# A change to a kernel

A Trainium2 kernel in raw Bass. Each change is traced through the code before it is run; then its result is given, and at the end why.

## The inputs

From the reference program:

~~~python
D_MODEL = 1024
BATCH = 1
SEQ = 512
DEPTH = 1
HEAD_DIM = 128
HEADS_PER_GROUP = 4
ATTN_GROUPS = ((128, 1), (512, 4), (2048, 16))
N_ATTN_GROUPS = len(ATTN_GROUPS)
ATTN_HEADS = HEADS_PER_GROUP * N_ATTN_GROUPS
ATTN_QK_WIDTH = ATTN_HEADS * HEAD_DIM
ATTN_OUT_WIDTH = HEADS_PER_GROUP * HEAD_DIM
BLOCK = 128
ROPE_THETA = 500000.0
ROPE_DIM = HEAD_DIM // 4
SSM_WIDTH = 512
SSM_GROUP = 16
SSM_GROUPS = SSM_WIDTH // SSM_GROUP
SSM_STATE = 64
DT_MIN = 0.001
DT_MAX = 0.1
D_FF = -(-8 * D_MODEL // (3 * 256)) * 256
PLE_DIM = 256
EPS = 1e-6
IN_WIDTH = 3 * ATTN_QK_WIDTH + SSM_WIDTH + 2 * D_MODEL
D_RNN = 1280
RNN_BLOCK = 64
N_RNN_BLOCKS = D_RNN // RNN_BLOCK
CONV_WIDTH = 4
LRU_C = 8.0
N_HEADS_MLA = 16
QK_NOPE = 64
QK_ROPE = 32
V_HEAD = 64
Q_LORA = 384
KV_LORA = 256
ROPE_THETA_2 = 10000.0
Q_BLOCK = 128
D_FF_2 = 2816
FFN_CONV = 3
D_IN = D_RNN + Q_LORA + KV_LORA + QK_ROPE + 2 * D_MODEL
_drawn_inputs = setup_inputs
def setup_inputs(seed=0):
    out = dict(first_inputs(seed))
    for name, value in second_inputs(seed + 1).items():
        if name != "x":
            out[name + "_2"] = value
    return out
def setup_inputs(seed=0):
    import zlib
    import numpy as np
    out = dict(_drawn_inputs(seed))
    spreads = {}
    factors = {'g_mix': 4.196,
     'a_re': 64.0,
     'a_im': 3.316,
     'log_dt': 3.399,
     'b_re': 4.681,
     'b_im': 4.644,
     'c_re': 4.599,
     'c_im': 4.662,
     'b_ada_2': 3.9,
     'norm1_g_2': 8.0,
     'conv_b_2': 7.179,
     'b_gate_a_2': 64.0,
     'b_gate_x_2': 59.294,
     'q_norm_g_2': 8.0,
     'w_uq_2': 2.888,
     'kv_norm_g_2': 8.0,
     'norm2_g_2': 8.0,
     'ffn_conv_b_2': 34.467,
     'final_g_2': 7.57}
    for name, (base, spread) in spreads.items():
        noise = np.random.default_rng([zlib.crc32(name.encode()), seed]).standard_normal(out[name].shape)
        drawn = base * np.exp(spread * noise) if base else spread * noise
        out[name] = __import__('jax').numpy.asarray(drawn.astype(out[name].dtype))
    for name, factor in factors.items():
        out[name] = (out[name] * factor).astype(out[name].dtype)
    return out
~~~

## The kernel

This version passes the check below. Parts that the changes do not touch are left out, as marked.

~~~python
import math
from contextlib import ExitStack
import numpy as np
import concourse.bass as bass
from concourse import mybir
F32 = mybir.dt.float32
F32R = mybir.dt.float32r
BF16 = mybir.dt.bfloat16
I32 = mybir.dt.int32
ALU = mybir.AluOpType
ACT = mybir.ActivationFunctionType
AX = mybir.AxisListType.X
ADD, SUB, MUL, MAX, MIN = ALU.add, ALU.subtract, ALU.mult, ALU.max, ALU.min
T = 512
CB = 8
W = CB * 128
NRAW, NHL = 4, 3
# ... lines 18 to 54 left out
class Counts:
# ... lines 56 to 63 left out
    def sig(self, kind, *key, by=1):
        name = SHARED.get(kind, kind)
        n = self.total.get(name, 0) + by
        self.total[name] = n
        if (kind,) + key in self.value:
            raise ValueError(f"{kind} {key} twice")
        self.value[(kind,) + key] = n
        return self.sem(kind), by
    def at(self, kind, *key):
        if self.known is None:
            return self.sem(kind), 1
        return self.sem(kind), self.known[(kind,) + key]
# ... lines 76 to 84 left out
XG, RBS = [(22, 23), (24, 25), (26, 27), (28, 29), (67, 68), (69, 70), (71, 72), (73, 74)], 66
N1 = [(2 * k, 2 * k + 1) for k in range(8)]
# ... lines 87 to 90 left out
LOW, HIGH, BB, CCP, PP, BL, CP, TT, BT, U4 = 30, 31, 32, 33, 34, (35, 36), 37, 40, (41, 42), 43
ER, EI, RW, DEC, BREP = 44, 45, 46, 47, (75, 76)
GR, GI, W1, W2, W3, H1, H2, Y4 = 48, 49, 50, 26, 27, 28, 29, 27
QT, KT, VT, VN, PT_, PR = (51, 54), (52, 55), (53, 56), (57, 58), (61, 62), (59, 60)
O = [[63 + 4 * g + h for h in range(4)] for g in range(3)]
AT = [(O[1][h], O[2][h]) for h in range(4)]
RN, RW2, SW = 77, 78, (46, 79)
ROWS = ((20, 21, 78), (58, 51, 52))
# ... lines 99 to 106 left out
CR, WADA, PART, POS2 = 20, (22, 24, 26), 28, 29
# ... lines 108 to 113 left out
QL, KL = [(49, 50), (30, 31), (72, 73)], [(32, 33), (47, 48)]
# ... lines 115 to 119 left out
QM, KM, PM, PTM, RM = (70, 71), (75, 78), 34, ((24, 25, 26, 27), (28, 29, 39, 40)), (79, 74)
GR2 = [66, 65, 64, 63, 62, 70, 71, 75]
ACTS2 = [(42 + 2 * m, 43 + 2 * m) for m in range(11)]
XS = [(20, 21), (22, 23), (24, 25), (26, 27), (28, 29), (42, 43), (44, 45), (46, 47)]
# ... lines 124 to 131 stand in the diff
def perm(ap, d):
    return ap if d == 1 else ap.rearrange("p (r l) -> p l r", r=d)
def nat(ap, d):
    return ap if d == 1 else ap.rearrange("p (l r) -> p l r", r=d)
def program(nc, blocks, wst, xT, pT, small, consts, pos1, pos2, cT, wadaT, bcmp, ccmp, gblk, spare, spare2, us, ys, shd, out):
    ctx = ExitStack()
    with ctx:
        def sb(name, shape, dt=F32):
            return ctx.enter_context(nc.sbuf_tensor(name, shape, dt))
        raw = sb("raw", [128, NRAW * W])
        whi = sb("whi", [128, NHL * W], F32R)
        wlo = sb("wlo", [128, NHL * W], F32R)
# ... lines 144 to 158 left out
        B = [ctx.enter_context(nc.psum_tensor(f"bank{i}", [128, 512], F32))[:, :] for i in range(8)]
        counts = Counts(nc, ctx)
        sig, at = counts.sig, counts.at
        def now(kind):
            return counts.sem(kind), counts.total[kind]
        def F(i, n=1):
            return tf[i] if n == 1 else wide[i]
        def R(i):
            return tr[i]
# ... lines 168 to 171 left out
        first, done = {}, {}
        def made(name, m):
            return at("blk", done[name, m])
        def chunk_at(name, m):
            return first.get((name, m), 0) // CB
        def on_pool(c):
            return first.get(("uq", 0), 10 ** 6) // CB <= c <= first.get(("pm", 2), 0) // CB
        def lo_at(c):
            return at("log" if on_pool(c) else "lov", c)
        M_PREV, M_DIAG, M_BLK, M_LAST, FAR = 0, 128, 256, 896, 3.0e38
        def score_parts(g, part):
# ... lines 183 to 188 stand in the diff
        def tensor(e):
            count = [0]
            def blk(name, k, m, bank, hi, lo, start, stop):
                n = count[0]
                count[0] += 1
                c = n // CB
                if n == 0:
                    e.wait_ge(*at("lo_a"))
                elif n % CB == 0 or n == 4:
                    e.wait_ge(*lo_at(c))
                blocks[n:n + 1] = [(name, k, m[1] if type(m) is tuple else m)]
                first.setdefault((name, m), n)
# ... lines 201 to 204 left out
                e.matmul(bank, wlo[:, o:o + 128], hi, start=False, stop=stop).then_inc(*sig("blk", n))
            def proj(name, m, bank, ops, ks=None, k0=0, need=None):
                for k in range(len(ops)) if ks is None else ks:
                    if need:
                        e.wait_ge(*at("oplo", need, k))
                    hi, lo = ops[k]
                    blk(name, k0 + k, m, bank, R(hi), R(lo), k == 0, k == len(ops) - 1)
            def proj2(a, ma, ba, b, mb, bb, ops, need, k0=0):
                for k in range(len(ops)):
                    proj(a, ma, ba, ops, [k], k0, need)
                    proj(b, mb, bb, ops, [k], k0)
            def total(name, acc, bank, last=7):
                e.wait_ge(*at("acc", name, last))
# ... lines 218 to 238 left out
            def turn(bank, tile, n, kind, *key):
                for c in range(n):
                    ins = e.transpose(bank[:, c * 128:(c + 1) * 128], F(tile)[:, c * 128:(c + 1) * 128], ident[:, :])
                ins.then_inc(*sig(kind, *key))
# ... lines 243 to 245 left out
            for k in range(8):
                e.wait_ge(*at("oplo", "xg", k))
                for j in range(4):
                    proj("in", 36 + j, B[4 + j], XG, [k])
                if k == 5:
# ... lines 251 to 261 stand in the diff
                bank = B[2 + part]
# ... lines 263 to 271 stand in the diff
                ins.then_inc(*sig("sc", b, part))
# ... lines 273 to 279 stand in the diff
                    elif n < 2:
                        src, keys = p0[:, n * 128:(2 * n + 1) * 128], [0] if n == 0 else [0, 1]
# ... lines 282 to 294 stand in the diff
                e.wait_ge(*at("cp", j))
# ... lines 296 to 301 stand in the diff
                        o = 640 * c + 160 * k
                        ins = e.matmul(B[7][:, k * 128:(k + 1) * 128], b0, F(CP, 3)[:, o:o + 128], start=c == 0, stop=c == 1)
                ins.then_inc(*sig("direct", j))
            def ssm_b(j):
                e.wait_ge(*at("bT", j, 1))
                e.wait_ge(*at("u4", j, 3))
                for c in range(2):
                    for k in range(4):
                        ks = slice(k * 128, (k + 1) * 128)
                        ins = e.matmul(B[5 + c][:, ks], F(BT[c])[:, ks], F(U4)[:, ks], start=True, stop=True)
                ins.then_inc(*sig("bu", j))
            def ssm_c(j):
                e.wait_ge(*at("T", j, 3))
                e.wait_ge(*at("state", j))
                for k in range(4):
                    ks, o = slice(k * 128, (k + 1) * 128), 160 * k + 32
                    e.matmul(B[7][:, ks], F(TT)[:, ks], F(U4)[:, ks], start=True, stop=False)
                    e.matmul(B[7][:, ks], F(CP, 3)[:, o:o + 128], F(H1)[:, ks], start=False, stop=False)
                    ins = e.matmul(B[7][:, ks], F(CP, 3)[:, 640 + o:768 + o], F(H2)[:, ks], start=False, stop=True)
                ins.then_inc(*sig("c", j))
            def rows(kind, g):
                bank = B[2 + g]
# ... lines 324 to 330 stand in the diff
                    ins = e.transpose(bank[0:4, n * 128:(n + 1) * 128], stat[:, c0:c0 + 4], ident[:, :])
                ins.then_inc(*sig("rows", kind, g))
            def share(h):
                if h == 0:
                    e.wait_ge(*at("wts"))
                    e.wait_ge(*at("sel_r"))
                for g in range(3):
# ... lines 338 to 400 stand in the diff
            def bank(*freed_by):
                e.wait_ge(*at(*freed[-4]))
# ... lines 403 to 405 left out
            proj2("ap", 0, ba, "ap", 1, bb, AT, "at")
# ... lines 407 to 441 left out
            def gate_rnn(i):
# ... lines 443 to 447 left out
                for c in range(2):
                    for x in range(2):
                        of, to = slice(64 * x, 64 * x + 64), slice(64 * (x ^ c), 64 * (x ^ c) + 64)
# ... lines 451 to 486 left out
            for hf in range(2):
                bs = []
                for k in range(2):
# ... lines 490 to 499 left out
                    hi, lo = KL[k]
# ... lines 501 to 734 left out
        def scalar(e):
            ready = [0]
            def prep(b):
                for c in range(ready[0], min(b // CB + 3, NCHUNK)):
                    e.wait_ge(*at("w%d" % (c % NRAW), c))
                    if c >= NHL:
                        e.wait_ge(*at("blk", CB * (c - NHL + 1) - 1))
                    e.activation(whi[:, c % NHL * W:(c % NHL + 1) * W], raw[:, c % NRAW * W:(c % NRAW + 1) * W],
                                 ACT.Copy).then_inc(*sig("hi", c))
                    ready[0] = c + 1
            def start_of(name, m):
                prep(first.get((name, m), 0))
# ... lines 747 to 772 left out
            def halves(name, n, w, ops, k0=0):
                for k in range(k0, n):
                    e.wait_ge(*at("w", name, k))
                    e.activation(R(ops[k][0]), F(w[k % len(w)]), ACT.Copy).then_inc(*sig("ophi", name, k))
# ... lines 777 to 781 left out
            def u_raw(j):
                e.wait_ge(*made("in", 36 + j))
                e.activation(F(U[j]).rearrange("p (r c) -> p c r", r=4), B[4 + j].rearrange("p (c r) -> p c r", r=4),
                             ACT.Copy).then_inc(*sig("u_raw", j))
            halves("n1", 8, (62, 63, 65), N1)
            def rope_table():
                e.wait_ge(*at("oplo", "n1", 7))
                e.activation(F(RBS).rearrange("p (r c) -> p c r", r=4), B[3].rearrange("p (c r) -> p c r", r=4),
                             ACT.Copy).then_inc(*sig("rb_sb"))
                e.wait_ge(*at("ang1", 0))
                e.activation(F(RS1), F(43), ACT.Sin).then_inc(*sig("sin", 1))
                e.wait_ge(*at("ang1", 1))
                e.activation(F(RC1), F(44), ACT.Sin).then_inc(*sig("cos", 1))
            def exps(b, part):
                g = b % 3
                h = b // 3
                e.wait_ge(*at("neg", b, part))
                for n, o, w in score_parts(g, part):
                    c, m = ST_D + g * 16 + n * 4 + h, ST_M + g * 16 + n * 4 + h
                    ins = e.activation(F(PR[part])[:, o:o + w], B[2 + part][:, o:o + w], ACT.Exp, scale=-1.0,
                                       bias=stat[:, m:m + 1], accum_out=stat[:, c:c + 1])
                ins.then_inc(*sig("p", b, part))
            def gate(j):
                e.wait_ge(*made("in", 40 + j))
                e.activation(F(GATE[j]), B[j % 2 if j < 15 else 4], ACT.Copy if j < 7 else ACT.Sigmoid).then_inc(*sig("gate", j))
            def rows(kind, g):
                e.wait_ge(*at("rows", kind, g))
                d = DIL[g]
                src = B[2 + g][0:4, :]
                src = src if d == 1 else src.rearrange("p (r l) -> p l r", r=d)
                e.activation(nat(F(ROWS[kind][g])[0:4, :], d), src, ACT.Copy).then_inc(*sig("rows_sb", kind, g))
            def attn_hi(h):
                e.wait_ge(*at("at_sum", h))
                e.activation(R(AT[h][0]), F(O[0][h]), ACT.Copy).then_inc(*sig("ophi", "at", h))
            def ssm_b(j):
                for c in range(2):
                    e.wait_ge(*at("bTp", j, c))
                    e.activation(F(BT[c]), B[5 + c], ACT.Copy).then_inc(*sig("bT", j, c))
            def ssm_again(j):
                e.wait_ge(*at("bl", j))
                for c in range(2):
                    src = F(BL[c]).rearrange("p (k r c) -> p k r c", k=4, r=4)[:, :, 0:1, :].to_broadcast([128, 4, 4, 32])
                    e.activation(F(BREP[c]).rearrange("p (k r c) -> p k r c", k=4, r=4), src, ACT.Copy).then_inc(
                        *sig("brep", j, c))
            def ssm_direct(j):
                e.wait_ge(*at("direct", j))
                t, b7 = (x.rearrange("p (k c) -> p k c", k=4) for x in (F(TT), B[7]))
                for r in range(4):
                    rs, o = slice(32 * r, 32 * r + 32), 32 * (3 - r)
                    e.activation(t[rs, :, o:128], b7[rs, :, 0:128 - o], ACT.Copy).then_inc(*sig("T", j, r))
# ... lines 832 to 861 stand in the diff
                        e.activation(F(ROWS[0][g])[0:4, :], F(ROWS[0][g])[0:4, :], ACT.Exp, scale=-1.0).then_inc(*sig("rex", g))
# ... lines 863 to 885 stand in the diff
                if a == 15:
                    attn_hi(0)
# ... lines 888 to 921 stand in the diff
                        e.activation(F(GATE[j]), F(GATE[j]), ACT.Sigmoid).then_inc(*sig("gsig", j))
                if a == 15:
                    attn_hi(1)
            prep(first.get(("in", 55), 0))
            gate(14)
            prep(first.get(("ap", 0), 0))
            gate(15)
            for m in range(2, 8):
                start_of("ap", m)
                if m == 2:
# ... lines 932 to 935 left out
                    for y in range(4):
                        e.wait_ge(*at("gelu", y))
                        e.activation(R(Y_OP[y][0]), F(U[y]), ACT.Copy).then_inc(*sig("ophi", "y", y))
            for m in range(8):
                start_of("gb", m)
                if m:
                    e.wait_ge(*at("mg", m - 1))
                    e.activation(R(N1[m - 1][0]), F(GATE[m - 1]), ACT.Copy).then_inc(*sig("ophi", "mg", m - 1))
                start_of("ga", m)
                e.wait_ge(*made("gb", m))
# ... lines 946 to 949 left out
            e.activation(R(N1[7][0]), F(GATE[7]), ACT.Copy).then_inc(*sig("ophi", "mg", 7))
            prep(first.get(("out", 0), 0) + 8)
            for k in range(2):
                e.wait_ge(*at("pT%d" % k))
                e.activation(R(P_OP[k][0]), F(P_RAW[k]), ACT.Copy).then_inc(*sig("ophi", "pl", k))
# ... lines 955 to 959 left out
            for m in range(8):
                start_of("pp", m)
                e.wait_ge(*made("pp", m))
# ... lines 963 to 973 left out
            for hf in range(2):
                for m in range(11 * hf, 11 * hf + 11):
                    if m:
                        start_of("fg", m)
                    if m % 11:
                        e.wait_ge(*at("fu_ev", m - 1))
                        e.activation(R(ACTS[(m - 1) % 11][0]), F(SILU[(m - 1) % 3]), ACT.Copy).then_inc(*sig("ophi", "fa", m - 1))
# ... lines 981 to 1034 left out
            def lru_sigmoids(i):
# ... lines 1036 to 1038 left out
                for x in range(2):
                    to, of = slice(64 * x, 64 * x + 64), slice(64 - 64 * x, 128 - 64 * x)
# ... lines 1041 to 1125 left out
            def q_copy(h):
                e.wait_ge(*made("uq", h // 2))
                pair(h, QM, B[0], "mq", 1.0)
            def k_copy(h):
                e.wait_ge(*made("uk", h // 2))
                pair(h, KM, B[1], "km", SC2)
# ... lines 1132 to 1280 left out
        def vector(e):
            ready = [0]
            def prep(b):
                for c in range(ready[0], min(b // CB + 3, NCHUNK)):
                    ready[0] = c + 1
                    if not on_pool(c):
                        h = c % NHL * W
                        e.wait_ge(*at("hi", c))
                        e.tensor_tensor(wlo[:, h:h + W], raw[:, c % NRAW * W:(c % NRAW + 1) * W], whi[:, h:h + W].bitcast(F32),
                                        SUB).then_inc(*sig("lov", c))
            def start_of(name, m):
                prep(first.get((name, m), 0))
# ... lines 1293 to 1302 left out
                e.tensor_scalar(stat[:, so:so + 4], bank[:, 0:4], 1.0 / width, 1e-6, MUL, ADD).then_inc(*sig("var", name))
# ... lines 1304 to 1322 left out
            def modulated(name, rb, w, ops, so, sh, ahead, amid=3):
                for k in range(9):
# ... lines 1325 to 1331 left out
                    if k:
                        hi, lo = ops[k - 1]
# ... lines 1334 to 1337 left out
            def sincos(kind, src, tmp):
# ... lines 1339 to 1342 left out
                e.tensor_scalar(src, src, PI_IN, -PI_IN, MIN, MAX).then_inc(*sig(kind, 0))
                e.wait_ge(*at(kind, 0))
                then(e.tensor_scalar(tmp, src, HALF_PI, 2 * math.pi, ALU.is_gt, MUL))
                then(e.scalar_tensor_tensor(out=tmp, in0=src, scalar=HALF_PI, in1=tmp, op0=ADD, op1=SUB))
                e.tensor_scalar(tmp, tmp, PI_IN, -PI_IN, MIN, MAX).then_inc(*sig(kind, 1))
# ... lines 1348 to 1355 left out
            e.tensor_tensor(wlo[:, 0:512], raw[:, 0:512], whi[:, 0:512].bitcast(F32), SUB).then_inc(*sig("lo_a"))
            for k in range(8):
                hi, lo = XG[k]
# ... lines 1359 to 1361 left out
                if k == 0:
                    e.wait_ge(*at("hi", 0))
                    e.tensor_tensor(wlo[:, 512:W], raw[:, 512:W], whi[:, 512:W].bitcast(F32), SUB).then_inc(*sig("lov", 0))
# ... lines 1365 to 1387 left out
            diagonal("n1", ST_1, 60)
            prep(3 * CB)
            scaled("n1", 8, X_RAW, lambda k: col("g_mix", k), B[3], (62, 63, 65), N1)
            prep(5 * CB)
# ... lines 1392 to 1395 left out
            e.wait_ge(*at("cst"))
            e.memset(maskb[:, 384:768], 0.0)
# ... lines 1398 to 1404 stand in the diff
            def decay():
                for _ in range(8):
# ... lines 1407 to 1425 left out
            def inputs():
# ... lines 1427 to 1438 left out
            def step_powers():
# ... lines 1440 to 1456 left out
            def rope(a):
                d = DIL[a % 3]
                n, w = F(RN)[0:64, :], F(RW2)[0:64, :]
                e.wait_ge(*at("k_sb", a))
                if a:
                    e.wait_ge(*at("ropek", a - 1))
# ... lines 1463 to 1469 left out
            def top(b, part):
                h, g = b // 3, b % 3
                bank = B[2 + part]
                e.wait_ge(*at("sc", b, part))
                for n, o, w in score_parts(g, part):
                    c = ST_M + g * 16 + n * 4 + h
                    mo = M_PREV if w == 256 else M_BLK if g == 2 else M_DIAG
                    ins = e.tensor_tensor_reduce(bank[:, o:o + w], bank[:, o:o + w], maskb[:, mo:mo + w], -SCALE, FAR, ADD, MIN,
                                                 stat[:, c:c + 1])
                ins.then_inc(*sig("neg", b, part))
# ... lines 1480 to 1493 left out
            def ssm_scan(j):
                e.tensor_tensor_scan(F(W1), F(DEC), F(GR), 0.0, MUL, ADD)
                e.tensor_tensor_scan(F(W2), F(DEC), F(GI), 0.0, MUL, ADD).then_inc(*sig("scan", j))
            def ssm_y(j):
                e.wait_ge(*at("yj%d" % j, 3))
                e.scalar_tensor_tensor(out=F(YJ[j]), in0=F(U[j]), scalar=col("dskip", j), in1=F(YJ[j]), op0=MUL, op1=ADD).then_inc(
                    *sig("yt", j))
            def relative():
                m0, m1, m2 = (F(s)[0:4, :] for s in ROWS[0])
# ... lines 1503 to 1509 left out
            def weights():
# ... lines 1511 to 1524 left out
                for g in range(3):
                    ins = e.tensor_copy(R(SHARE[g])[0:4, :], F(ROWS[0][g])[0:4, :])
                then(ins)
                for g in range(3):
                    ins = e.tensor_tensor(R(SHARE[g])[32:36, :], F(ROWS[0][g])[0:4, :], R(SHARE[g])[0:4, :].bitcast(F32), SUB)
                ins.then_inc(*sig("wts"))
            def combine(h):
                for g in range(3):
                    e.wait_ge(*at("bc", h, g))
                    e.tensor_tensor(F(O[g][h]), F(O[g][h]), B[2 + g], MUL).then_inc(*sig("omul", h, g))
                e.wait_ge(*at("omul", h, 1))
# ... lines 1536 to 1556 stand in the diff
                    weights()
                if a == 15:
                    combine(0)
                if a == 16:
                    combine(3)
# ... lines 1562 to 1590 stand in the diff
                    combine(2)
                    low("at", 0, F(O[0][0]), *AT[0])
                if a == 16:
                    low("at", 3, F(O[0][3]), *AT[3])
            prep(first.get(("in", 55), 0))
            prep(first.get(("ap", 0), 0) + 8)
            for m in range(8):
# ... lines 1598 to 1601 left out
                e.wait_ge(*(at("gsig", m) if m < 7 else at("gate", 7)))
                e.wait_ge(*made("ap", m))
                e.tensor_tensor(F(GATE[m]), F(GATE[m]), B[m % 4], MUL).then_inc(*sig("ap", m))
            for m in range(8):
# ... lines 1606 to 1611 left out
                e.wait_ge(*made("ga", m))
# ... lines 1613 to 1620 left out
            for m in range(8):
# ... lines 1622 to 1624 left out
                e.wait_ge(*made("out", m))
# ... lines 1626 to 1671 left out
            def ada(m):
# ... lines 1673 to 1678 left out
                to = F(PART)[:, m:m + 1] if m < 48 else stat[:, 187 + m:188 + m]
# ... lines 1680 to 1683 left out
                e.scalar_tensor_tensor(out=scl[:, S_N1:S_N1 + 8], in0=mod[:, 8:16], scalar=1.0, in1=col("n1", 0, 8), op0=ADD, op1=MUL)
# ... lines 1685 to 1739 left out
            def raw_lo(name, k, ops, so):
                hi, lo = ops[k]
# ... lines 1742 to 1763 left out
            e.tensor_scalar(stat[:, ST_R12:ST_R12 + 4], B[4][:, 0:4], 1.0 / 1024, 1e-12, MUL, ADD).then_inc(*sig("var", "r12"))
# ... lines 1765 to 1900 left out
            def mrope(h):
                to = slice(64, 96) if h % 2 == 0 else slice(0, 32)
# ... lines 1903 to 2049 left out
        def gpsimd(e):
            ready = [0]
            def prep(b):
                for c in range(ready[0], min(b // CB + 3, NCHUNK)):
                    ready[0] = c + 1
                    if on_pool(c):
                        h = c % NHL * W
                        e.wait_ge(*at("hi", c))
                        e.tensor_tensor(wlo[:, h:h + W], raw[:, c % NRAW * W:(c % NRAW + 1) * W], whi[:, h:h + W].bitcast(F32),
                                        SUB).then_inc(*sig("log", c))
            def start_of(name, m):
                prep(first.get((name, m), 0))
# ... lines 2062 to 2149 left out
            def ssm_cp(j):
                dst = [F(CP, 3)[:, 640 * c:640 * c + 640].rearrange("p (k n c) -> p k n c", k=4, n=5) for c in range(2)]
                src = [half(F(CCP), 0), half(F(CCP), 1)]
# ... lines 2153 to 2237 left out
        def sync(e):
            ready = [0]
            def chunks(n):
                for c in range(ready[0], min(n, NCHUNK)):
                    ready[0] = c + 1
                    if c >= NRAW:
                        e.wait_ge(*lo_at(c - NRAW))
                    e.dma_start(raw[:, c % NRAW * W:(c % NRAW + 1) * W], wst[c]).then_inc(*sig("w%d" % (c % NRAW), c, by=16))
            def until(name, m):
                chunks(chunk_at(name, m) + 6)
            e.dma_start(sm[:, :], small[:, :]).then_inc(*sig("small", by=16))
            e.dma_start(raw[:, 0:512], wst[0][:, 0:512]).then_inc(*sig("sp0", "w", by=16))
            for k in range(8):
                e.dma_start(F(X_RAW[k]), xT[k]).then_inc(*sig("io%d" % k, 0, by=16))
                if k == 0:
                    e.dma_start(raw[:, 512:W], wst[0][:, 512:W]).then_inc(*sig("w0", 0, by=16))
# ... lines 2254 to 2256 left out
            e.dma_start(ident[:, :], consts[:, 0:128]).then_inc(*sig("ident", by=16))
# ... lines 2258 to 2260 left out
            e.dma_start(F(64), consts[:, 0:512]).then_inc(*sig("cst", by=16))
            e.dma_start(F(45), bcmp[:, :]).then_inc(*sig("bcmp", by=16))
            e.dma_start(F(CCP), ccmp[:, :]).then_inc(*sig("ccmp", by=16))
            def load_shift(x, so):
# ... lines 2265 to 2267 left out
                e.dma_start(F(CR, 2), shd[x].rearrange("p k -> (p k)").unsqueeze(0).to_broadcast([128, 1024])).then_inc(
                    *sig("shr", x, by=16))
            def load_u(j):
# ... lines 2271 to 2273 left out
                src = us[j].rearrange("(k q) (r c) -> q k r c", k=4, r=4)
                for r in range(4):
                    e.dma_start(F(U4)[32 * r:32 * r + 32, :].rearrange("q (k c) -> q k c", k=4), src[:, :, 3 - r, :]).then_inc(
                        *sig("u4", j, r, by=16))
            until("in", 16)
# ... lines 2279 to 2281 left out
            until("in", 25)
            e.wait_ge(*at("sin", 1))
            load_u(0)
            for j in range(4):
                if j == 3:
# ... lines 2287 to 2293 stand in the diff
                    load_u(j + 1)
                e.wait_ge(*at("ysd", j))
                dst = F(YJ[j]).rearrange("p (i c) -> p i c", i=4)
                src = ys[j].rearrange("(i q) (k c) -> q i k c", i=4, k=4)
                for k in range(4):
                    e.dma_start(dst[32 * k:32 * k + 32], src[:, :, k, :]).then_inc(*sig("yj%d" % j, k, by=16))
            until("ap", 7)
# ... lines 2301 to 2305 left out
            e.wait_ge(*made("ga", 7))
# ... lines 2307 to 2309 left out
            e.dma_start(F(CR, 2), cT[:, :]).then_inc(*sig("cT", by=16))
            for m in range(51):
# ... lines 2312 to 2322 left out
                e.dma_start(F(WADA[m % 3], 2), wadaT[m]).then_inc(*sig("wa%d" % (m % 3), m, by=16))
# ... lines 2324 to 2327 left out
            e.dma_start(F(WADA[0], 2), wadaT[51]).then_inc(*sig("wa0", 51, by=16))
# ... lines 2329 to 2331 left out
            e.wait_ge(*made("fd", (1, 7)))
# ... lines 2333 to 2344 left out
            e.wait_ge(*made("in2", 31))
# ... lines 2346 to 2388 left out
def lay_out(x):
# ... lines 2390 to 2393 left out
    parts = dict(
        g_mix=columns(x["g_mix"], 8), g_ffn=columns(x["g_ffn"], 8), g_final=columns(x["g_final"], 8),
        n1=columns(x["norm1_g_2"], 8), n2=columns(x["norm2_g_2"], 8), gf2=columns(x["final_g_2"], 8),
# ... lines 2397 to 2402 left out
        ldt=columns(np.repeat(x["log_dt"][0], 64), 16),
        if1=np.tile(invf1, 8)[:, None], sg1=np.tile(rs([-np.ones(16, f), np.ones(16, f)]), 4)[:, None],
        if2=np.tile(invf2, 8)[:, None], sg2=np.tile(rs([-np.ones(16, f), np.ones(16, f)]), 4)[:, None])
    small = np.empty((128, NSMALL), f)
    for n, w in SMALL:
        small[:, SOFF[n]:SOFF[n] + w] = parts[n]
    q, k = np.arange(128)[:, None], np.arange(128)[None, :]
    neg = f(-1e30)
    consts = np.zeros((128, 1152), f)
# ... lines 2412 to 2418 stand in the diff
    bc = np.empty((128, 2, 16, 16), f)
    cc = np.empty((128, 2, 16, 16), f)
    for c, (bn, cn) in enumerate((("b_re", "c_re"), ("b_im", "c_im"))):
        for g in range(32):
            i, half = g // 2, g % 2
            bc[64 * half:64 * half + 64, c, i, :] = x[bn][0, g]
            cc[64 * half:64 * half + 64, c, i, :] = np.asarray(x[cn][0, g]).T
    gb = np.zeros((5, 128, 2, 2, 128), f)
    for i in range(10):
        for c, n in enumerate(("w_gate_a_2", "w_gate_x_2")):
# ... lines 2429 to 2456 left out
def kernel(**inputs):
# ... lines 2458 to 2467 left out
    us = nc.dram_tensor("us", (4, 128, T), F32, kind="Internal").ap()
    ys = nc.dram_tensor("ys", (4, 128, T), F32, kind="Internal").ap()
    shd = nc.dram_tensor("shd", (2, 128, 8), F32, kind="Internal").ap()
    blocks = []
    program(nc, blocks, wst, spare=spare, spare2=spare2, us=us, ys=ys, shd=shd, out=out, **args)
# ... lines 2473 to 2476 left out
~~~

## The check

Each version is built for the chip and then run in the instruction-level simulator with its race detector on. The run must end, and the outputs must be finite and agree with the reference within bounds. A version can fail by a data race, a semaphore race, a deadlock, NaN or inf, wrong values, a read of memory that it has not written, or a refusal by the build. The simulator fills memory that was never written with NaN and refuses most reads of bytes that still belong to an earlier tile. The race detector takes semaphore waits and drains, with what follows from them, as order. Queue order serves between TensorE's matmuls and transposes, except in the row-tile case below; on another engine it does not order a compute instruction's write after an earlier compute instruction's read, whatever the distance. It also counts as data races, when nothing orders them, two engines on one PSUM bank and 32-partition quadrant, reads included; two matmuls from different row tiles of one tiling mode into one bank and quadrant; and two Pool instructions in which different Q7 cores both read or both write the same 16 partitions, the cores being counted from each operand's start partition. A wait on an engine's compute instruction covers its earlier compute instructions. Most reads of SBUF or PSUM bytes last written under another tensor's name are refused, padding included.

## Change 1, to the kernel above

~~~diff
--- before.py
+++ after.py
@@ -124,8 +124,8 @@
 XS2 = [(16, 17), (18, 19), (20, 21), (22, 23), (27, 28), (29, 30), (31, 32), (42, 43)]
 OG, OT = range(0, 8), range(8, 16)
 CG, CU = (64, 65, 66), (67, 68, 69)
-WIDE = {CP: 3, CR: 2, WADA[0]: 2, WADA[1]: 2, WADA[2]: 2, PM: 5}
-DIL = (1, 4, 16)
+WIDE = {O[0][0]: 4, O[1][0]: 4, O[2][0]: 4, CP: 3, CR: 2, WADA[0]: 2, WADA[1]: 2, WADA[2]: 2, PM: 5}
+DIL = (1, 4, 4)
 SCALE = 1.0 / math.sqrt(128.0)
 SC2 = 1.0 / math.sqrt(96.0)
 SHUF = list(range(16, 32)) + list(range(16))
@@ -183,6 +183,11 @@
             if g:
                 return [(n, n * 128, 128) for n in range(4)]
             return [[(0, 0, 128), (1, 128, 256)], [(2, 0, 256), (3, 256, 256)]][part]
+        def ssm_step(a):
+            for j, s in enumerate((1, 5, 9, 12)):
+                if 0 <= a - s < 3:
+                    return j, a - s
+            return 0, None
         def prob(h, n):
             o = 1280 * (h % 2) + (1152, 896, 512, 0)[n]
             return wide[PM][:, o:o + (n + 1) * 128]
@@ -251,11 +256,36 @@
                     total("n1", 59, B[2])
                 if k == 6:
                     spread("n1", 60, B[3])
-            def free_a(s):
-                a, part = s // 3, s % 3
-                if a < 12:
-                    return at(("q_sb", "k_sb", "v_sb")[part], a)
-                return at("gate", s - 36)
+            def token_block(tile, g, n):
+                if g == 0:
+                    return R(tile)[:, n * 128:(n + 1) * 128]
+                return R(tile).rearrange("p (l r) -> p r l", r=4)[:, n, :]
+            def group_v(g):
+                for k in range(8):
+                    n0 = count[0]
+                    count[0] += 4
+                    c = n0 // CB
+                    if n0 % CB == 0:
+                        e.wait_ge(*lo_at(c))
+                    blocks[n0:n0 + 4] = [("in", k, 24 + 4 * g + x) for x in range(4)]
+                    for x in range(4):
+                        first.setdefault(("in", 24 + 4 * g + x), n0)
+                    o = c % NHL * W + n0 % CB * 128
+                    hi, lo = N1[k]
+                    for n in range(4):
+                        done["v", 4 * g + n] = n0 + n
+                        bank = B[n if g == 1 else 4 + n]
+                        if k == 0:
+                            if g == 0:
+                                e.wait_ge(*at("u_raw", n))
+                            elif g == 1:
+                                e.wait_ge(*(at("q_sb", 0), at("k_sb", 0), at("var", "n1"), at("rb_sb"))[n])
+                            else:
+                                e.wait_ge(*at("v_sb", 0, n))
+                        e.matmul(bank, token_block(hi, g, n), whi[:, o:o + 512], start=k == 0, stop=False)
+                        e.matmul(bank, token_block(lo, g, n), whi[:, o:o + 512], start=False, stop=False)
+                        e.matmul(bank, token_block(hi, g, n), wlo[:, o:o + 512], start=False, stop=k == 7).then_inc(
+                            *sig("blk", n0 + n))
             def score(b, part):
                 h, g = b // 3, b % 3
                 q, k = F(QT[b % 2]), F(KT[b % 2])
@@ -263,9 +293,13 @@
                 if part == 0:
                     e.wait_ge(*at("ropek", b))
                     if b:
-                        e.wait_ge(*at("o_sb", b - 1))
+                        e.wait_ge(*at("p", b - 1, 0))
+                    else:
+                        e.wait_ge(*at("v_sb", 1, 2))
                 elif b >= 3:
                     e.wait_ge(*at("pt1", b - 3))
+                else:
+                    e.wait_ge(*at("v_sb", 1, 3))
                 for n, o, w in score_parts(g, part):
                     k0 = (n - 1) * 128 if w == 256 else n * 128
                     ins = e.matmul(bank[:, o:o + w], q[:, n * 128:(n + 1) * 128], k[:, k0:k0 + w], start=True, stop=True)
@@ -273,7 +307,7 @@
             def values(b):
                 g = b % 3
                 e.wait_ge(*at("pt1" if g == 0 else "pt0", b))
-                vn, p0, p1 = F(VN[b % 2]), F(PT_[0]), F(PT_[1])
+                vn, p0, p1 = F(O[g][b // 3]), F(PT_[0]), F(PT_[1])
                 for n in range(4):
                     if g:
                         src, keys = p0[:, n * 128:(n + 1) * 128], [n]
@@ -282,13 +316,16 @@
                     else:
                         src, keys = p1[:, (n - 2) * 256:(n - 1) * 256], [n - 1, n]
                     for x, kb in enumerate(keys):
-                        ins = e.matmul(B[2][:, n * 128:(n + 1) * 128], vn[:, kb * 128:(kb + 1) * 128],
+                        ins = e.matmul(B[4][:, n * 128:(n + 1) * 128], vn[:, kb * 128:(kb + 1) * 128],
                                        src[:, x * 128:(x + 1) * 128], start=x == 0, stop=x == len(keys) - 1)
                 ins.then_inc(*sig("pv", b))
             def ssm_turn(j):
                 e.wait_ge(*at("bl", j))
                 if j:
                     e.wait_ge(*at("ssm_t", j - 1))
+                else:
+                    e.wait_ge(*at("v_sb", 2, 1))
+                    e.wait_ge(*at("v_sb", 2, 2))
                 for c in range(2):
                     turn(B[5 + c], BL[c], 4, "bTp", j, c)
             def ssm_direct(j):
@@ -296,6 +333,8 @@
                 e.wait_ge(*at("brep", j, 1))
                 if j:
                     e.wait_ge(*at("y4", j - 1))
+                else:
+                    e.wait_ge(*at("v_sb", 2, 3))
                 for k in range(4):
                     for c in range(2):
                         b0 = F(BREP[c])[:, k * 128:(k + 1) * 128]
@@ -324,7 +363,7 @@
                 if kind:
                     e.wait_ge(*at("rows_sb", 0, g))
                 else:
-                    e.wait_ge(*at(*(("o_sb", 11), ("pt1", 9), ("pt0", 11))[g]))
+                    e.wait_ge(*at(*(("p", 11, 0), ("pt1", 9), ("o_sb", 11))[g]))
                     e.wait_ge(*at("p", 11, 0))
                 for n in range(4):
                     c0 = (ST_D if kind else ST_M) + g * 16 + n * 4
@@ -338,63 +377,63 @@
                     if h:
                         e.wait_ge(*at("omul", h - 1, g))
                     e.matmul(B[2 + g], R(SELR)[0:64, h * 128:(h + 1) * 128], R(SHARE[g])[0:64, :], start=True, stop=True).then_inc(*sig("bc", h, g))
-            for a in range(17):
+            proj2("in", 0, B[0], "in", 12, B[1], N1, "n1")
+            for g in range(3):
+                group_v(g)
+            for a in range(1, 17):
                 b = a - 1
-                att = 0 <= b < 12
-                j, phase = (a - 3) // 3, (a - 3) % 3
-                if not 0 <= j < 4:
-                    phase = None
-                for part in range(3):
-                    s = 3 * a + part
-                    m = part * 12 + a % 3 * 4 + a // 3 if a < 12 else 40 + s - 36
-                    if a == 0 and part < 2:
-                        if part == 0:
-                            proj2("in", 0, B[0], "in", 12, B[1], N1, "n1")
-                        continue
-                    if s == 2:
-                        e.wait_ge(*at("u_raw", 2))
+                att = b < 12
+                j, phase = ssm_step(a)
+                for part in range(2 if a < 12 else 3):
+                    t = 3 * (a - 12) + part
+                    last = part == (1 if a < 12 else 2)
+                    if a < 12:
+                        m = part * 12 + a % 3 * 4 + a // 3
+                        bank = B[part]
+                        if a == 1:
+                            e.wait_ge(*at("v_sb", 1, part))
+                        else:
+                            e.wait_ge(*at(("q_sb", "k_sb")[part], a - 1))
                     else:
-                        e.wait_ge(*free_a(s - 2))
-                    bank = B[6 if s == 2 else s % 2]
-                    proj("in", m, bank, N1, range(4))
-                    if att and part == 0 and b:
-                        score(b, 0)
-                    if att and part == 1 and b % 3 == 0:
-                        score(b, 1)
-                    if att and part == 2 and b % 3 == 0:
-                        e.wait_ge(*at("p", b, 1))
-                        turn(B[3], PR[1], 4, "ptr1", b)
-                    proj("in", m, bank, N1, range(4, 8))
+                        m = 40 + t
+                        bank = B[t % 2]
+                        if t < 2:
+                            e.wait_ge(*at(("q_sb", "k_sb")[t], 11))
+                        else:
+                            e.wait_ge(*at("gate", t - 2))
+                    proj("in", m, bank, N1, range(3))
+                    if part == 0 and 2 <= a <= 13 and (a - 2) % 3 == 0:
+                        e.wait_ge(*at("p", a - 2, 1))
+                        turn(B[3], PR[1], 4, "ptr1", a - 2)
+                    proj("in", m, bank, N1, range(3, 6))
+                    if part == 0 and 2 <= a <= 13:
+                        values(a - 2)
+                    proj("in", m, bank, N1, range(6, 8))
                     if part == 0:
-                        if b == 0:
-                            score(0, 0)
                         if att:
-                            e.wait_ge(*at("v_sb", b))
-                            if b:
-                                e.wait_ge(*at("pt0", b - 1))
-                            else:
-                                e.wait_ge(*at("u_raw", 3))
-                            turn(B[4], VT[b % 2], 4, "vtr", b)
-                    if part == 1 and phase == 0:
-                        ssm_turn(j)
-                    if part == 1 and phase == 1:
-                        ssm_direct(j)
+                            score(b, 0)
+                            if b % 3 == 0:
+                                score(b, 1)
+                        if phase == 0:
+                            ssm_turn(j)
+                        if phase == 1:
+                            ssm_direct(j)
                     if part == 1 and att:
-                        e.wait_ge(*at("vn", b))
                         e.wait_ge(*at("p", b, 0))
+                        if b:
+                            e.wait_ge(*at("o_sb", b - 1))
+                        else:
+                            e.wait_ge(*at("v_sb", 2, 0))
                         turn(B[4], PR[0], 3 if b % 3 == 0 else 4, "ptr0", b)
-                    if part == 2:
-                        if att:
-                            values(b)
-                        if phase == 0:
-                            ssm_b(j)
-                        if phase == 2:
-                            ssm_c(j)
-                    if a == 13 and part < 2:
+                    if last and phase == 0:
+                        ssm_b(j)
+                    if last and phase == 2:
+                        ssm_c(j)
+                    if a == 13 and part:
                         for g in range(3):
-                            rows(part, g)
-                    if 8 <= s - 36 <= 11:
-                        share(s - 44)
+                            rows(part - 1, g)
+                    if a >= 12 and 8 <= t <= 11:
+                        share(t - 8)
             e.wait_ge(*at("pt0", 11))
             proj("in", 55, B[4], N1)
             freed = [("gate", 14), ("gate", 13), ("omul", 3, 0), ("omul", 3, 1)]
@@ -832,30 +871,60 @@
             def ssm_y(j):
                 e.wait_ge(*at("c", j))
                 e.activation(F(Y4), B[7], ACT.Copy).then_inc(*sig("y4", j))
-            for a in range(17):
+            def q_copy(a):
+                d = DIL[a % 3]
+                e.wait_ge(*made("in", a % 3 * 4 + a // 3))
+                if a:
+                    e.wait_ge(*at("ropek", a - 1))
+                e.activation(F(RN)[0:32, :], B[0][0:32, :], ACT.Copy).then_inc(*sig("qn", a))
+                e.activation(perm(F(QT[a % 2]), d), nat(B[0], d), ACT.Copy).then_inc(*sig("q_sb", a))
+            def k_copy(a):
+                d = DIL[a % 3]
+                e.wait_ge(*made("in", 12 + a % 3 * 4 + a // 3))
+                e.activation(F(RN)[32:64, :], B[1][0:32, :], ACT.Copy).then_inc(*sig("kn", a))
+                e.activation(perm(F(KT[a % 2]), d), nat(B[1], d), ACT.Copy).then_inc(*sig("k_sb", a))
+            def v_copies(g):
+                to = F(O[g][0], 4).rearrange("p (h c) -> p h c", h=4)
+                if g == 0:
+                    e.wait_ge(*at("masks"))
+                    e.wait_ge(*at("u", 3))
+                for n in range(4):
+                    e.wait_ge(*at("blk", done["v", 4 * g + n]))
+                    src = B[n if g == 1 else 4 + n].rearrange("p (h c) -> p h c", h=4)
+                    e.activation(to[:, :, n * 128:(n + 1) * 128], src, ACT.Copy).then_inc(*sig("v_sb", g, n))
+            start_of("in", 0)
+            start_of("in", 12)
+            q_copy(0)
+            k_copy(0)
+            rope_table()
+            for g in range(3):
+                for i in range(4):
+                    prep(first.get(("in", 24 + 4 * g), 0) + CB * i)
+                    if g and i == 0:
+                        v_copies(g - 1)
+            for a in range(1, 17):
                 b = a - 1
-                att = 0 <= b < 12
+                att = b < 12
                 m0 = a % 3 * 4 + a // 3
-                j, phase = (a - 3) // 3, (a - 3) % 3
-                if not 0 <= j < 4:
-                    phase = None
+                j, phase = ssm_step(a)
                 if a < 12:
                     start_of("in", m0)
                 else:
                     start_of("in", 40 + 3 * (a - 12))
+                if a == 1:
+                    v_copies(2)
                 if 2 <= a <= 13:
+                    if (a - 2) % 3 == 0:
+                        e.wait_ge(*at("ptr1", a - 2))
+                        e.activation(F(PT_[1]), B[3], ACT.Copy).then_inc(*sig("pt1", a - 2))
                     d = DIL[(a - 2) % 3]
                     e.wait_ge(*at("pv", a - 2))
-                    src = B[2] if d == 1 else B[2].rearrange("p (r l) -> p l r", r=d)
+                    src = B[4] if d == 1 else B[4].rearrange("p (r l) -> p l r", r=d)
                     e.activation(nat(F(O[(a - 2) % 3][(a - 2) // 3]), d), src, ACT.Copy).then_inc(*sig("o_sb", a - 2))
-                if 1 <= a <= 12:
-                    d = DIL[b % 3]
-                    e.wait_ge(*made("in", 24 + b % 3 * 4 + b // 3))
-                    e.activation(perm(F(VT[b % 2]), d), nat(B[(3 * b + 2) % 2 if b else 6], d), ACT.Copy).then_inc(*sig("v_sb", b))
                 if a > 12:
                     gate(3 * (a - 12) - 1)
-                if a in (6, 9, 12, 15):
-                    ssm_y((a - 6) // 3)
+                if a in (4, 8, 12, 15):
+                    ssm_y((4, 8, 12, 15).index(a))
                 if a == 14:
                     for g in range(3):
                         e.wait_ge(*at("rel", g))
@@ -863,23 +932,20 @@
                 if a == 16:
                     attn_hi(2)
                 if a < 12:
-                    d = DIL[a % 3]
+                    q_copy(a)
                     start_of("in", 12 + m0)
-                    e.wait_ge(*made("in", m0))
-                    if a:
-                        e.wait_ge(*at("ropek", a - 1))
-                    e.activation(F(RN)[0:32, :], B[3 * a % 2][0:32, :], ACT.Copy).then_inc(*sig("qn", a))
-                    e.activation(perm(F(QT[a % 2]), d), nat(B[3 * a % 2], d), ACT.Copy).then_inc(*sig("q_sb", a))
                 else:
                     start_of("in", 41 + 3 * (a - 12))
                     gate(3 * (a - 12))
                 if att:
-                    e.wait_ge(*at("vtr", b))
-                    e.activation(F(VN[b % 2]), B[4], ACT.Copy).then_inc(*sig("vn", b))
                     exps(b, 0)
-                if a == 13:
-                    for g in range(3):
-                        rows(0, g)
+                    if b % 3 == 0:
+                        exps(b, 1)
+                if phase == 0:
+                    ssm_b(j)
+                    ssm_again(j)
+                if phase == 1:
+                    ssm_direct(j)
                 if a == 14:
                     e.wait_ge(*at("selp"))
                     e.activation(R(SELR)[0:64, :], F(SELP)[0:64, :], ACT.Copy).then_inc(*sig("sel_r"))
@@ -888,34 +954,18 @@
                 if a == 16:
                     attn_hi(3)
                 if a < 12:
-                    start_of("in", 24 + m0)
-                    e.wait_ge(*made("in", 12 + m0))
-                    e.activation(F(RN)[32:64, :], B[(3 * a + 1) % 2][0:32, :], ACT.Copy).then_inc(*sig("kn", a))
-                    e.activation(perm(F(KT[a % 2]), d), nat(B[(3 * a + 1) % 2], d), ACT.Copy).then_inc(*sig("k_sb", a))
-                    if a == 0:
-                        rope_table()
+                    k_copy(a)
                 else:
                     start_of("in", 42 + 3 * (a - 12))
                     gate(3 * (a - 12) + 1)
-                if phase == 0:
-                    ssm_b(j)
-                    ssm_again(j)
-                if phase == 1 and not (att and b % 3 == 0):
-                    ssm_direct(j)
                 if att:
-                    if b % 3 == 0:
-                        exps(b, 1)
                     e.wait_ge(*at("ptr0", b))
                     w = 384 if b % 3 == 0 else 512
                     e.activation(F(PT_[0])[:, 0:w], B[4][:, 0:w], ACT.Copy).then_inc(*sig("pt0", b))
-                    if phase == 1 and b % 3 == 0:
-                        ssm_direct(j)
-                    if b % 3 == 0:
-                        e.wait_ge(*at("ptr1", b))
-                        e.activation(F(PT_[1]), B[3], ACT.Copy).then_inc(*sig("pt1", b))
                 if a == 13:
-                    for g in range(3):
-                        rows(1, g)
+                    for kind in range(2):
+                        for g in range(3):
+                            rows(kind, g)
                 if a == 14:
                     for j in range(7):
                         e.wait_ge(*at("gate", j))
@@ -1398,7 +1448,6 @@
             e.tensor_copy(maskb[:, 0:384], F(64)[:, 128:512])
             e.tensor_copy(maskb[:, 768:896], F(64)[:, 256:384]).then_inc(*sig("masks"))
             e.wait_ge(*at("masks"))
-            start_of("in", 24)
             e.wait_ge(*at("sin", 1))
             e.wait_ge(*at("cos", 1))
             then(e.tensor_scalar(F(RS1), F(RS1), col("sg1"), None, MUL))
@@ -1536,21 +1585,24 @@
                 then(e.tensor_tensor(F(O[0][h]), F(O[0][h]), F(O[1][h]), ADD))
                 e.wait_ge(*at("omul", h, 2))
                 e.tensor_tensor(F(O[0][h]), F(O[0][h]), F(O[2][h]), ADD).then_inc(*sig("at_sum", h))
-            for a in range(17):
+            rope(0)
+            for i in range(12):
+                prep(first.get(("in", 24), 0) + CB * i)
+                if i == 3:
+                    decay()
+                if i == 5:
+                    inputs()
+                if i == 7:
+                    step_powers()
+            for a in range(1, 17):
                 b = a - 1
-                att = 0 <= b < 12
+                att = b < 12
                 m0 = a % 3 * 4 + a // 3
-                j, phase = (a - 3) // 3, (a - 3) % 3
-                if not 0 <= j < 4:
-                    phase = None
+                j, phase = ssm_step(a)
                 if a < 12:
                     start_of("in", m0)
                 else:
                     start_of("in", 40 + 3 * (a - 12))
-                if att:
-                    top(b, 0)
-                if a == 1:
-                    decay()
                 if phase == 1:
                     ssm_in(j, 0)
                 if a == 14:
@@ -1562,29 +1614,25 @@
                     for y in range(4):
                         ssm_y(y)
                     low("at", 1, F(O[0][1]), *AT[1])
+                if att:
+                    top(b, 0)
+                    if b % 3 == 0:
+                        top(b, 1)
                 if a < 12:
                     start_of("in", 12 + m0)
                 else:
                     start_of("in", 41 + 3 * (a - 12))
-                if att and b % 3 == 0:
-                    top(b, 1)
-                if a == 1:
-                    inputs()
-                if a == 2:
-                    step_powers()
                 if phase == 1:
                     ssm_in(j, 1)
+                    ssm_scan(j)
                 if a == 15:
                     combine(1)
                 if a == 16:
                     low("at", 2, F(O[0][2]), *AT[2])
                 if a < 12:
-                    start_of("in", 24 + m0)
                     rope(a)
                 else:
                     start_of("in", 42 + 3 * (a - 12))
-                if phase == 1:
-                    ssm_scan(j)
                 if a == 13:
                     relative()
                 if a == 15:
@@ -2287,7 +2335,7 @@
                     until("in", 43)
                     e.wait_ge(*at("sc", 11, 0))
                     e.dma_start(F(SELP)[0:64, :], consts[0:64, 640:1152]).then_inc(*sig("selp", by=16))
-                until("in", (3 * j + 6) % 3 * 4 + (3 * j + 6) // 3 if j < 2 else 40 + 9 * (j - 2))
+                until("in", (5, 10, 40, 49)[j])
                 e.wait_ge(*at("y4", j))
                 e.dma_start(ys[j], F(Y4)).then_inc(*sig("ysd", j, by=16))
                 if j < 3:
@@ -2412,7 +2460,7 @@
     consts[:, 0:128] = np.eye(128, dtype=f)
     consts[:, 128:256] = np.where(k >= q, f(0), neg)
     consts[:, 256:384] = np.where(k <= q, f(0), neg)
-    consts[:, 384:512] = np.where((k <= q) & (k // 32 == q // 32), f(0), neg)
+    consts[:, 384:512] = np.where((k <= q) & (k % 4 == q % 4), f(0), neg)
     consts[:, 512:640] = 1
     for h in range(4):
         consts[[h, 32 + h], 640 + h * 128:640 + (h + 1) * 128] = 1
~~~

### Trace

1. Hunks.
- `WIDE` gains `O[g][0]: 4` (tiles 63-66, 67-70, 71-74); `DIL` becomes (1,4,4).
- `ssm_step`: phases start at a = 1, 5, 9, 12.
- `group_v`: V is computed token-major into B[4..7] (g=0,2) or B[0..3] (g=1); `free_a` is removed.
- `score`: new waits for B[2], B[3].
- `values`: reads V from `O[g][h]`, writes B[4].
- `ssm_turn`, `ssm_direct`: `v_sb` waits at j=0.
- `rows`: waits changed.
- Tensor, scalar and vector loops are reordered; VT/VN are gone; `v_copies` is new.
- Sync `until` targets change; the mask becomes `k % 4 == q % 4`.

2. Weight ring. Blocks: u is 0-31, proj2 32-47, group 0 48-79 (chunks 6-9), group 1 80-111 (10-13), group 2 112-143 (14-17). `n0` is a multiple of 4, so the 512 columns stay inside a chunk. `sig("blk", n0+n)` covers every key once. `blk 8c+7` is the n=3 increment of the odd k, which is the chunk's last matmul, so `prep`'s wait still frees whi and wlo. Scalar `prep(48+8i)` stays within three chunks of the block it names; at g=1, i=0 it readies chunk 12, which needs blk 79 and, through DMA 12, `lo_at(8)`. Vector reaches that in its prep loop after `rope(0)`, which needs `k_sb 0` and probably the sine tables, all issued earlier. No cycle forms in the printed lines.

3. Banks in `group_v`.
- g=0: B[4+n] waits `u_raw n`.
- g=1: B0 waits `q_sb 0`, which covers `qn`; B1 waits `k_sb 0`; B2 (the `total` bank) waits `var n1`; B3 waits `rb_sb`. The vector reads of B3 in `scaled` precede `oplo n1 7`, which `rope_table` waits on.
- g=2: waits `v_sb 0,n`, which scalar issues after prep(80), while the tensor engine runs group 1.

Each n owns a whole bank with `start=k == 0`, so no two open groups share one. Operands are F32R, the output is 128×512. The strided stationary operand starts at 4n bytes, which meets the element rule of the Trainium skill, "SBUF — State Buffer".

4. `wide[O[g][0]]` is a new name over tiles 63-74. Does the simulator see reads under another name? `values` reads `F(O[g][h])` after writes through `F(O[g][0], 4)`. The definitions of `tf` and `wide` are left out, so this cannot be decided.

5. Earlier occupants of 63-74 before `v_copies`.
- 63 and 65 are N1 work tiles: scalar's own `halves` reads and vector's low reads precede `oplo n1 7`, which scalar waited on in `rope_table`. The low half depends on `ophi`, in lines left out.
- 64 holds the constants, read by the mask copies; `at("masks")` closes it.
- 66 is RBS, written by scalar at `rb_sb`. Any RBS reader is in omitted lines; `at("u", 3)` is also defined there.
- 67-74 are XG, read by the u matmuls, which complete before blk 79.

6. `o_sb` overwrites `O[g][h]` after `at("pv", a-2)`, which follows all reads of V. `values(b)` waits `pt0 b` or `pt1 b`, later on scalar than `v_copies(2)` at a=1, so V is present.

7. Layout. Matmul n gives out[token, 4 heads×128]; `to[:, h, n*128:]` puts block n of head h into `O[g][h]`, with m = 24+4g+h as before. For g>0, block n is tokens 4l+n, matching `perm` with r=4. For dilation 16, the tokens 4l+r and 4l'+r differ by a multiple of 16 when l ≡ l' mod 4, which is the new mask; causality is l' ≤ l. Window 2048 exceeds 512, so no bound is lost. `rows` and `o_sb` invert with d=4, and the `stat` columns follow the same blocks. The values agree.

8. B4. Tensor order per a: `values(a-2)` at part 0, `ptr0(a-1)` at part 1. `values(b)` waits `pt0 b` (or the later `pt1 b`), the last read of B4. `ptr0(b)` waits `o_sb b-1`, or `v_sb 2,0` at b=0. At the end, `proj("in",55,B[4])` waits `pt0 11` only, and `o_sb 11` reads B4 later than that; `rows(0,2)` has already waited `o_sb 11` on the tensor engine, which orders it.

9. PT_[0] is rewritten at `pt0 b` after `ptr0 b`, which follows `values(b-1)` on TensorE; matmuls complete in program order per the Trainium skill, "PSUM — Partial Sum Buffer". PT_[1] is covered likewise by `ptr1`. PR[0] is rewritten by `exps(b,0)` after `neg`, after `sc b`, after `ptr0 b-1`.

10. B2 and B3. `score(b,0)` waits `p b-1,0`; `score(b,1)` waits `pt1 b-3` or `v_sb 1,3`. `ptr1` waits `p,1`. Vector's `top(b,1)` on B3 overlaps scalar's exps on B2, which are different banks. In `rows`, g=0 waits `p 11,0`, g=1 `pt1 9`, g=2 (B4) `o_sb 11`. Kind 1 waits `rows_sb 0,g`; scalar copies kind 0 first, after `gate(4)`, whose projection precedes them on tensor at a=13 part 1. D is read after `p 11,0`.

11. B0/B1. a=1 waits `v_sb 1,part`; later trips wait `q_sb`/`k_sb a-1`; t≥2 waits `gate t-2`. Scalar issues gate 0,1 (a=12), 2,3,4 (a=13), up to 11,12,13 (a=16), then 14. Tensor t=2 needs gate 0, t=14 needs gate 12, both earlier than what they feed. `relative` at a=13 sits after prep for block m=45; scalar issues that chunk's hi before `rows`. QT[a%2] rewrite: `made` for q(a) follows `score(a-2)` on TensorE.

12. Deadlock within one trip. Scalar at a: `pt1`, `o_sb`, `q_copy`, `exps`, `k_copy`, `pt0`. Tensor needs `pt0 a-2` from the previous trip, `ropek a-1` from vector's previous trip, and `p` before `ptr0`. Scalar's `start_of("in",12+m0)` readies chunks up to k(a)+2, needing the block end of q(a), already issued before `score`. Its DMA needs lo of chunk k(a)-2, done by vector earlier.

13. SSM banks. j=0 uses B5, B6 after `v_sb 2,1` and `2,2`, and B7 after `v_sb 2,3`. j=2 runs a=9,10,11; j=3 runs 12,13,14. `ssm_y(2)` is at the start of a=12 after `c 2` (a=11); `ssm_direct(3)` at a=13 waits `y4 2`. `ssm_b(3)` at a=12 needs `u4 3`: sync runs `until("in",40)` (chunks to q-index a=12 plus 5, needing lo one chunk ahead, reachable), waits `y4 2`, then loads. For j=1: `until("in",5)` is a=4, y4 0 at a=4, u4 1 is needed at a=5. For j=3, `until 49` is a=15, matching y4 3.

14. Moved vector work. `decay`, `inputs`, `step_powers` now run before a=1, after `rope(0)`. They need `bcmp` and `ccmp`, DMAs issued before sync's `until("in", 16)`. Sync's `until("in",25)` now means chunk 6+6; it is reachable. Their bodies, and the gpsimd schedule that produces `bl` and `cp`, are left out, and gpsimd is unchanged; whether its work tiles 26-29 and 48-50 are free at the earlier phases cannot be read. Y4=27 aliases W2; `ssm_scan(j+1)` writes W2 only after `bu j+1`, after `u4`, whose relation to `ysd` is in omitted lines.

15. Weighing. No printed line shows a fault that is certain. The open risks are the new wide names over 63-74 (a refused read), the earlier SSM timing against the unchanged gpsimd order (race or deadlock), and the strided F32R stationary operand. The riskiest new access is `v_copies(0)` writing tiles 63-66, closed by `oplo n1 7`, `at("masks")` and `at("u", 3)`. The forecast is a pass, with moderate confidence.

Verdict before the run: it passes the check (chance of passing: 62 in 100).

### Result

The version read memory that it had not written, or went out of bounds.

~~~text
RuntimeError: Attempt to read data for sbuf tensor tile63 (id: 149) accessed memory that's potentially conflicting with
  - wide63 (line 154, 
~~~

## Trying a fix

Step 4 located it. The message's `tile63` is `F(O[0][0])`, read by `values(0)`; `wide63`, made at line 154, is `F(O[0][0], 4)`, under which `v_copies(0)` wrote. `values` must read all three groups through the wide name, offset by 512 columns per head.

~~~diff
--- before.py
+++ after.py
@@ -308,5 +308,5 @@
                 g = b % 3
                 e.wait_ge(*at("pt1" if g == 0 else "pt0", b))
-                vn, p0, p1 = F(O[g][b // 3]), F(PT_[0]), F(PT_[1])
+                vn, p0, p1 = F(O[g][0], 4)[:, b // 3 * 512:(b // 3 + 1) * 512], F(PT_[0]), F(PT_[1])
                 for n in range(4):
                     if g:
~~~

The slice names the same 512 columns that each head's tile holds, and V was last written there under that wide name. `o_sb` rewrites only its own head's tile, after `pv`, and `combine` reads it by tile name, so later heads keep wide ownership. No wait, size or bank changes. The remaining risk is a second fault behind this one: the SSM phases moved against pool work in lines left out. Chance of passing: 70 in 100.

The patched version passed the check.

The run confirms that reading V through the wide name satisfies the check; it was not run on a chip. The patch only quiets the check: provided that the wide name lies over the four tiles, which rests on left-out lines, the program reads the same bytes as before. It gives up no overlap and no part of the change. The forecast's SSM risk did not show in this run, and the printed code shows no other place to mend.

## Why change 1 failed

The deciding rule comes from the statement of the check, not from a skill page: most reads of bytes last written under another tensor's name are refused. In the earlier kernel V went through `F(VN[b % 2])` for both the write and the read, and no wide name covered the `O` tiles.

The allocation is left out. If the wide name lies exactly over its four tiles, both names reach the same bytes and only the checker objects.

The trace in hindsight. Step 4 asked the right question and left it undecided: "The definitions of `tf` and `wide` are left out, so this cannot be decided." The statement of the check already answers whether reads under another name are refused; only whether `tf` and `wide` are separate tensors was open. The `WIDE` line gains its own entries for `O[g][0]`, which pointed to separate ones. The printed uses of CP stay on one name: `ssm_cp`, `ssm_direct` and `ssm_c` all use `F(CP, 3)`. The new code departed from that habit.

Step 6 closed with "so V is present", which tested order only and not the name. Step 15 listed "a refused read" as an open risk, yet ranked the write in `v_copies(0)` as riskiest and forecast a pass. The SSM timing and the strided operand that it also named are unchanged in the patched version, which passed.

Step 14 also misread an alias: in `GR, GI, W1, W2, W3, H1, H2, Y4 = 48, 49, 50, 26, 27, 28, 29, 27` the tile 27 of Y4 is that of W3, while W2 is 26, so its argument about `ssm_scan` writing W2 does not concern Y4.

To carry over. When a change writes bytes under one of several names that cover them, such as a wide alias `F(i, 4)` or a single tile `F(i)`, check that every read of those bytes up to their next write uses that same name. A semaphore wait orders the read but does not satisfy the checker's name rule.
